# A change to a kernel

A Trainium2 kernel in Tile for eight cores. Each change is traced through the code before it is run; then its result is given, and at the end why.

## The inputs

From the reference program:

~~~python
D_MODEL = 1024
BATCH = 1
SEQ = 512
DEPTH = 2
N_A_LAYERS = DEPTH // 2
N_B_LAYERS = DEPTH - N_A_LAYERS
HG_EXPAND = 128
HG_HEADS = D_MODEL // HG_EXPAND
HG_DV = D_MODEL // HG_HEADS
HG_CHUNK = 32
ATT_HEAD_DIM = 64
ATT_Q_HEADS = D_MODEL // ATT_HEAD_DIM
ATT_KV_HEADS = 2
ATT_GROUP = ATT_Q_HEADS // ATT_KV_HEADS
WINDOW = 128
D_FF = 2816
CONV_WIDTH = 3
EPS = 1e-6
kernel_name = 'yoco_hgrn2_swa_sink_alibi_convffn'
F32 = jnp.float32
_drawn_inputs = setup_float32
def setup_float32(seed: int = 0) -> dict:
    key = jax.random.key(0)
    ks = jax.random.split(key, 18)
    D = D_MODEL
    HQD = ATT_Q_HEADS * ATT_HEAD_DIM
    KVD = ATT_KV_HEADS * ATT_HEAD_DIM
    def w(k, shape, fan_in):
        return jax.random.normal(k, shape, F32) * fan_in ** -0.5
    def gain(k, shape):
        return 1.0 + 0.02 * jax.random.normal(k, shape, F32)
    return {
        'x': jax.random.normal(ks[0], (BATCH, SEQ, D), F32),
        'hg_norm': gain(ks[1], (N_A_LAYERS, D)),
        'hg_w_in': w(ks[2], (N_A_LAYERS, D, 4 * D), D),
        'hg_lb_logits': 0.1 * jax.random.normal(ks[3], (N_A_LAYERS + 1, D), F32),
        'hg_out_norm': gain(ks[4], (N_A_LAYERS, HG_DV)),
        'hg_w_out': w(ks[5], (N_A_LAYERS, D, D), D),
        'kv_norm': gain(ks[6], (D,)),
        'w_kv': w(ks[7], (D, 2 * KVD), D),
        'attn_norm': gain(ks[8], (N_B_LAYERS, D)),
        'attn_w_q': w(ks[9], (N_B_LAYERS, D, HQD), D),
        'attn_sinks': 0.5 * jax.random.normal(ks[10], (N_B_LAYERS, ATT_Q_HEADS), F32),
        'attn_w_o': w(ks[11], (N_B_LAYERS, HQD, D), HQD),
        'ffn_norm': gain(ks[12], (DEPTH, D)),
        'ffn_w_up': w(ks[13], (DEPTH, D, 2 * D_FF), D),
        'ffn_conv_w': w(ks[14], (DEPTH, CONV_WIDTH, D_FF), CONV_WIDTH),
        'ffn_conv_b': 0.02 * jax.random.normal(ks[15], (DEPTH, D_FF), F32),
        'ffn_w_down': w(ks[16], (DEPTH, D_FF, D), D_FF),
        'final_norm': gain(ks[17], (D,)),
    }
def setup_float32(seed=0):
    import zlib
    import numpy as np
    out = dict(_drawn_inputs(seed))
    spreads = {}
    factors = {'hg_norm': 2.838,
     'hg_lb_logits': 6.956,
     'hg_out_norm': 4.387,
     'kv_norm': 8.0,
     'attn_norm': 8.0,
     'attn_sinks': 89.925,
     'ffn_norm': 3.058,
     'ffn_conv_b': 4.302,
     'final_norm': 23.687}
    for name, (base, spread) in spreads.items():
        noise = np.random.default_rng([zlib.crc32(name.encode()), seed]).standard_normal(out[name].shape)
        drawn = base * np.exp(spread * noise) if base else spread * noise
        out[name] = __import__('jax').numpy.asarray(drawn.astype(out[name].dtype))
    for name, factor in factors.items():
        out[name] = (out[name] * factor).astype(out[name].dtype)
    return out
def setup_inputs():
    return {k: jnp.asarray(v).astype(jnp.bfloat16) for k, v in setup_float32(0).items()}
~~~

## The kernel

This version passes the check below. Lines that stand in the diff are not repeated here, as marked.

~~~python
import math
from concourse import mybir
import concourse.bass as bass
from concourse.masks import make_identity
AF = mybir.ActivationFunctionType
ALU = mybir.AluOpType
AX = mybir.AxisListType
BF = mybir.dt.bfloat16
F32 = mybir.dt.float32
HF = mybir.dt.float16
I32 = mybir.dt.int32
P = 128
D = 1024
KD = 8
S = 512
NCH = 2
T = S // NCH
R = 8
TO = T // R
FF = 2816
FC = FF // R
JT = [(0, 128), (128, 128), (256, 96)]
EPS = 1e-6
HD = 64
GROUPS = [list(range(8))]
def input_shard_spec():
    all8 = ("core_a", "core_b", "hbm")
    return {
        "hg_lb_logits": (None, all8),
        "attn_w_q": (None, None, all8),
        "attn_sinks": (None, all8),
        "ffn_conv_w": (None, None, all8),
        "ffn_conv_b": (None, all8),
        "ffn_w_down": (None, all8, None),
    }
def kernel(tc, ins, outs):
    nc = tc.nc
    out = outs[0]
    V, A, G, PE = nc.vector, nc.scalar, nc.gpsimd, nc.tensor
    from contextlib import ExitStack
    with ExitStack() as es:
        wp = es.enter_context(tc.sbuf_pool(name="wp", bufs=1))
        xp = es.enter_context(tc.sbuf_pool(name="xp", bufs=1))
        kp = es.enter_context(tc.sbuf_pool(name="kp", bufs=2))
        pm = es.enter_context(tc.psum_pool(name="pm", bufs=1))
        def ps(tag, shape, dt=F32, bufs=2):
            return pm.tile(shape, dt, name=tag, tag=tag, bufs=bufs)
        def mm(dt=F32, n=512):
            return ps("mm", [P, n], dt, 4)
        def sm(shape, dt=F32):
            return ps("sm", shape, dt, 4)
        A.preload_act_table_set("natural_log_exp_and_others")
        slp = xp.tile([P, 16], F32, name="slp")
        for h in range(16):
            G.memset(slp[:, h:h + 1], -(2.0 ** (-(h + 1) / 2.0)))
        xt = [wp.tile([P, D], BF, name=f"xt{i}") for i in range(4)]
        stge = xp.tile([16, P], BF, name="stge")
        V.memset(stge[:], 0.0)
        stgl = xp.tile([48, P], BF, name="stgl")
        V.memset(stgl[:], 0.0)
        nc.scalar.dma_start(out=stge[0:8, :], in_=ins["hg_norm"][0].rearrange("(d p) -> d p", p=P))
        nc.scalar.dma_start(out=stge[8:10, :], in_=ins["hg_lb_logits"][:, :])
        nc.scalar.dma_start(out=stge[10:11, :], in_=ins["hg_out_norm"][:, :])
        for i in range(2):
# ... lines 65 to 75 stand in the diff
        nc.sync.dma_start(out=myslp[:], in_=slp[:, bass.ds(pid * 2, 2)])
        for r0, ap in ((0, ins["kv_norm"][:]), (8, ins["attn_norm"][0]), (16, ins["ffn_norm"][:, :].flatten()), (32, ins["final_norm"][:])):
            n = 16 if r0 == 16 else 8
            nc.sync.dma_start(out=stgl[r0:r0 + n, :], in_=ap.rearrange("(d p) -> d p", p=P))
        stgc = xp.tile([8, FC], BF, name="stgc")
        nc.sync.dma_start(out=stgc[0:6, :], in_=ins["ffn_conv_w"][:, :, :].rearrange("l k n -> (l k) n"))
        nc.sync.dma_start(out=stgc[6:8, :], in_=ins["ffn_conv_b"][:, :])
        sinkrow = xp.tile([P, 2], BF, name="sinkrow")
        nc.sync.dma_start(out=sinkrow[:], in_=ins["attn_sinks"][0:1, :].to_broadcast([P, 2]))
        wup = [wp.tile([P, KD, 2, FC], BF, name=f"wup{l}") for l in range(2)]
        wdn = [[wp.tile([P, D], BF, name=f"wdn0{j}") for j in range(3)]]
        def ld_up(l, g, k0, k1):
            return nc.sync.dma_start(out=wup[l][:, k0:k1, g, :], in_=ins["ffn_w_up"][l, k0 * P:k1 * P, bass.ds(pid * FC + g * FF, FC)].rearrange("(k p) n -> p k n", p=P))
        def ld_dn(l, j):
            o, n = JT[j]
            return nc.sync.dma_start(out=wdn[l][j][0:n, :], in_=ins["ffn_w_down"][l, o:o + n, :])
        def ld_sq(w, ap, k0, k1):
            return nc.sync.dma_start(out=w[:, k0:k1, :], in_=ap[k0 * P:k1 * P, :].rearrange("(k p) n -> p k n", p=P))
        wout = [wp.tile([P, D], BF, name=f"wout{k}") for k in range(KD)]
        for k in range(KD):
            nc.sync.dma_start(out=wout[k][:], in_=ins["hg_w_out"][0, k * P:(k + 1) * P, :])
        for g in range(2):
            ld_up(0, g, 0, 8)
        last = [ld_dn(0, j) for j in range(3)][1:]
        def chained(f):
            nonlocal last
            i = f()
            tc.add_manual_dep(i.ins, last[0].ins.name, mybir.DependencyInfo(mybir.DependencyClass.Sync, mybir.DependencyReason.DATA), reason="weight stream depth")
            last = [last[1], i]
        wq = wp.tile([P, KD, P], BF, name="wq")
        wkv = wp.tile([P, KD, 2, HD], BF, name="wkv")
        for k in range(0, 8, 4):
            chained(lambda: ld_sq(wq, ins["attn_w_q"][0], k, k + 4))
        for g in range(2):
            chained(lambda: nc.sync.dma_start(out=wkv[:, :, g, :], in_=ins["w_kv"][:, bass.ds((pid // 4) * HD + g * 128, HD)].rearrange("(k p) n -> p k n", p=P)))
        wo = [wp.tile([P, D], BF, name=f"wo{k}", tag=f"win{k}" if k < 4 else f"xt{k - 4}") for k in range(KD)]
        for k in range(KD):
            chained(lambda: nc.sync.dma_start(out=wo[k][:], in_=ins["attn_w_o"][0, k * P:(k + 1) * P, :]))
        for k in range(0, 8, 2):
            for g in range(2):
                chained(lambda: ld_up(1, g, k, k + 2))
        wdn.append([wp.tile([P, D], BF, name=f"wdn1{j}", tag=f"wout{j}") for j in range(3)])
        for j in range(3):
            chained(lambda: ld_dn(1, j))
        ident = xp.tile([P, P], BF, name="ident")
        make_identity(nc, ident[:])
        identh = xp.tile([P, P], HF, name="identh")
        V.tensor_copy(identh[:], ident[:])
        ones = xp.tile([P, P], BF, name="ones")
        V.memset(ones[:], 1.0)
        eps = xp.tile([P, 1], F32, name="eps")
        V.memset(eps[:], EPS)
        c40 = xp.tile([P, 1], F32, name="c40")
        V.memset(c40[:], 40.0)
        one = xp.tile([P, 1], F32, name="one")
        V.memset(one[:], 1.0)
        mask32 = xp.tile([P, T], F32, name="mask32")
        V.memset(mask32[:], 1.0)
        V.memset(mask32[:].rearrange("p (n t) -> p n t", t=32)[:, :, 0:1], 0.0)
        blk = xp.tile([P, 4, P], HF, name="blk")
        G.memset(blk[:], 1.0)
        G.affine_select(out=blk[:], in_=blk[:], pattern=[[-32, 4], [0, P]], compare_op=ALU.is_ge, fill=0.0, base=0, channel_multiplier=1)
        G.affine_select(out=blk[:], in_=blk[:], pattern=[[32, 4], [0, P]], compare_op=ALU.is_ge, fill=0.0, base=31, channel_multiplier=-1)
        cmask = xp.tile([P, 2, P], F32, name="cmask")
        G.memset(cmask[:], 1.0)
        G.affine_select(out=cmask[:], in_=cmask[:], pattern=[[0, 2], [1, P]], compare_op=ALU.is_ge, fill=0.0, base=0, channel_multiplier=-1)
        G.affine_select(out=cmask[:], in_=cmask[:], pattern=[[0, 2], [-32, 4], [0, 32]], compare_op=ALU.is_ge, fill=0.0, base=0, channel_multiplier=1)
        asb = [xp.tile([P, 2, P], HF, name=f"asb{c}") for c in range(NCH)]
        for c in range(NCH):
            G.memset(asb[c][:], 0.0)
        disti = xp.tile([P, 2 * P], I32, name="disti", tag="gate0")
        G.iota(disti[:], pattern=[[-1, 2 * P]], base=P, channel_multiplier=1)
        distf = xp.tile([P, 2 * P], F32, name="distf", tag="gate1")
        G.tensor_copy(distf[:], disti[:])
        bias = []
        for a in range(2):
            b = xp.tile([P, 2 * P], F32, name=f"bias{a}")
            G.tensor_scalar(b[:], distf[:], myslp[:, a:a + 1], None, op0=ALU.mult)
# ... lines 154 to 162 stand in the diff
        PE.transpose(pve[:], stge[:], ident[0:16, 0:16])
        vece = xp.tile([P, 16], F32, name="vece")
        V.tensor_copy(vece[:], pve[:])
        lbd = xp.tile([P, 1], F32, name="lbd")
# ... lines 167 to 173 stand in the diff
        V.tensor_scalar(nom[:], lb[:], 1.0, None, op0=ALU.subtract)
        QS = 128.0 ** -0.5
        onv = xp.tile([P, 1], F32, name="onv")
        V.tensor_scalar(onv[:], vece[:, 10:11], QS, None, op0=ALU.mult)
        CW = KD * TO
        def bufs(name, shape):
            return [xp.tile(shape, HF, name=f"{name}{c}") for c in range(NCH)]
# ... lines 181 to 187 stand in the diff
        def gather(dst, src, pat="R p f -> S p R f"):
            s = cc.sems[next(semi)]
            inc = cc.remote_dma_broadcast_einops(dst[:], src, remote_sem=s, repeat=pat)
            cc.wait_inc(s, inc, acquire=[dst[:]])
        def a2a(dst, src):
            s = cc.sems[next(semi)]
            inc = cc.remote_dma_broadcast_einops(dst[:], src, remote_sem=s, rearrange="R p S f -> S p R f")
            cc.wait_inc(s, inc, acquire=[dst[:]])
        def norm(c, gain, dst):
            h = hT[c]
            sq = kp.tile([P, KD, TO], BF, name="sq")
            A.activation(sq[:], h[:], AF.Square)
            ss = sm([P, TO])
            for d in range(KD):
                PE.matmul(ss[:], lhsT=ones[:], rhs=sq[:, d, :], start=d == 0, stop=d == KD - 1)
            src = h
            if gain is not None:
                hg = kp.tile([P, KD, TO], F32, name="hg", tag="ec")
                V.tensor_tensor(hg[:], h[:], vec[gain].unsqueeze(2).to_broadcast([P, KD, TO]), op=ALU.mult)
                src = hg
            l = kp.tile([P, TO], F32, name="nl")
            A.activation(l[:], ss[:], AF.Ln, scale=1.0 / D, bias=eps[:])
            y = kp.tile([P, TO], F32, name="ny")
            A.activation(y[:], l[:], AF.Exp, scale=-0.5)
            V.tensor_tensor(dst, src[:], y[:].unsqueeze(1).to_broadcast([P, KD, TO]), op=ALU.mult)
        def norm_gather(c, gain, dst):
            xn = kp.tile([P, KD, TO], HF, name="xn")
            norm(c, gain, xn[:])
            gather(dst, xn[:].rearrange("p d t -> p (d t)"))
        def rk(buf, k, r0=0, r1=R):
            return buf[:, r0:r1, k * TO:(k + 1) * TO]
        def proj_out(c, src, w):
            p = sm([P, KD, TO])
            for d in range(KD):
                for k in range(KD):
# ... lines 223 to 229 stand in the diff
                junk = kp.tile([P, D], BF, name="xjunk", tag="acw", bufs=3)
                if i == 0:
                    A.activation(junk[:], xi[:], AF.Square, accum_out=ss[:, 0:1])
                else:
                    V.scalar_tensor_tensor(junk[:], xi[:], 1.0, xi[:], op0=ALU.mult, op1=ALU.mult, accum_out=ss[:, 1:2])
            l = kp.tile([P, 2], F32, name="xl")
            A.activation(l[:], ss[:], AF.Ln, scale=1.0 / D, bias=eps[:])
            rs = kp.tile([P, 2], F32, name="xrs")
            A.activation(rs[:], l[:], AF.Exp, scale=-0.5)
            pts = [mm(HF, 4 * T) for _ in range(2)]
            for i in range(2):
                xh = kp.tile([P, D], HF, name="xh", tag="acw", bufs=3)
                V.tensor_scalar(xh[:], xt[2 * c + i][:], rs[:, i:i + 1], None, op0=ALU.mult)
                for d in range(KD):
                    o = (d % 4) * T + i * P
                    PE.transpose(pts[d // 4][:, o:o + P], xh[:, d * P:(d + 1) * P], identh[:])
# ... lines 246 to 271 stand in the diff
            pvt = sm([P, 2, P], HF)
            for i in range(2):
# ... lines 274 to 299 stand in the diff
            V.tensor_scalar(kk[:], tf[c][:], nom[:], om[:], op0=ALU.mult, op1=ALU.add)
            lf = kp.tile([P, T], F32, name="lf")
            A.activation(lf[:], fg[:], AF.Ln)
            cum = kp.tile([P, T], F32, name="cum")
            V.tensor_tensor_scan(cum[:], mask32[:], lf[:], 0.0, op0=ALU.mult, op1=ALU.add)
            c3 = cum[:].rearrange("p (n t) -> p n t", t=32)
            ec = kp.tile([P, T], F32, name="ec")
            A.activation(ec[:], cum[:], AF.Exp)
            e = kp.tile([P, T // 32, 32], F32, name="e")
            V.tensor_tensor(e[:], c3, c3[:, :, 15:16].to_broadcast([P, T // 32, 32]), op=ALU.subtract)
            e2 = kp.tile([P, T], F32, name="e2")
            V.tensor_scalar(e2[:], e[:].rearrange("p n t -> p (n t)"), 85.0, -85.0, op0=ALU.min, op1=ALU.max)
            eq = kp.tile([P, T], F32, name="eq")
            A.activation(eq[:], e2[:], AF.Exp)
            en = kp.tile([P, T], F32, name="en")
            A.activation(en[:], e2[:], AF.Exp, scale=-1.0)
            dl = kp.tile([P, T // 32, 32], F32, name="dl")
            V.tensor_tensor(dl[:], c3[:, :, 31:32].to_broadcast([P, T // 32, 32]), c3, op=ALU.subtract)
            ek = kp.tile([P, T], F32, name="ek")
            A.activation(ek[:], dl[:].rearrange("p n t -> p (n t)"), AF.Exp)
            qt = kp.tile([P, T], F32, name="qt")
            V.tensor_tensor(qt[:], qp[c][:], eq[:], op=ALU.mult)
            kt = kp.tile([P, T], F32, name="kt")
            V.tensor_tensor(kt[:], kk[:], en[:], op=ALU.mult)
            kh = kp.tile([P, T], HF, name="kh")
            V.tensor_tensor(kh[:], kk[:], ek[:], op=ALU.mult)
            qh = kp.tile([P, T], HF, name="qh")
            V.tensor_tensor(qh[:], qp[c][:], ec[:], op=ALU.mult)
            pa = sm([P, 2, P])
            for i in range(2):
                PE.matmul(pa[:, i, :], lhsT=kt[:, i * P:(i + 1) * P], rhs=qt[:, i * P:(i + 1) * P], start=True, stop=True)
            V.copy_predicated(asb[c][:], cmask[:].bitcast(I32), pa[:])
            pk = sm([P, 2, P], HF)
            for i in range(2):
                PE.transpose(pk[:, i, :], kh[:, i * P:(i + 1) * P], identh[:])
            khT = kp.tile([P, 2, P], HF, name="khT")
            A.activation(khT[:], pk[:], AF.Copy)
            po = sm([P, 2, P])
            for i in range(2):
                vbk = kp.tile([P, 4, P], HF, name="vbk")
                G.tensor_tensor(vbk[:], blk[:], vb[c][:, i, :].unsqueeze(1).to_broadcast([P, 4, P]), op=ALU.mult)
                pkv = mm()
                PE.matmul(pkv[:], lhsT=khT[:, i, :], rhs=vbk[:].rearrange("p j n -> p (j n)"), start=True, stop=True)
                PE.matmul(po[:, i, :], lhsT=vb[c][:, i, :], rhs=asb[c][:, i, :], start=True, stop=False)
                for j in range(4):
                    n = c * 8 + i * 4 + j
                    col = i * P + j * 32
                    if n > 0:
                        PE.matmul(po[:, i, j * 32:(j + 1) * 32], lhsT=Sb[:], rhs=qh[:, col:col + 32], start=False, stop=j == 3)
                    if n < 15:
                        Sn = kp.tile([P, P], F32, name="Sf", bufs=3)
                        if n == 0:
                            V.tensor_copy(Sn[:], pkv[:, 0:P])
                        else:
# ... lines 354 to 360 stand in the diff
            PE.matmul(pss[:], lhsT=ones[:], rhs=so[:], start=True, stop=True)
            lr = kp.tile([P, T], F32, name="lr", tag="dl")
            A.activation(lr[:], pss[:], AF.Ln, scale=QS * QS / P, bias=eps[:])
            rr = kp.tile([P, T], F32, name="rr", tag="ek")
            A.activation(rr[:], lr[:], AF.Exp, scale=-0.5)
            gr = kp.tile([P, T], F32, name="gr", tag="cum")
            V.tensor_tensor(gr[:], rr[:], tg[c][:], op=ALU.mult)
# ... lines 368 to 373 stand in the diff
        def ffn(l, x_of, rx):
            gate = []
            for j, (o, n) in enumerate(JT):
                t = xp.tile([P, 2 + S], F32, name=f"gate{l}{j}", tag=f"gate{j}")
                V.memset(t[:, 0:2], 0.0)
                gate.append(t)
            acts = [[None] * 3 for _ in range(NCH)]
            def up(c, j):
                o, n = JT[j]
                p = mm()
                for g in range(2):
                    for k in range(KD):
# ... lines 386 to 412 stand in the diff
                            PE.matmul(p[:, dd * T:(dd + 1) * T], lhsT=wdn[l][j][0:n, d * P:(d + 1) * P], rhs=acts[c][j][0:n, :], start=j == 0, stop=j == 2)
                    src = p[:].rearrange("p (d r t) -> p d r t", d=2, r=R)
                    dst = part[:, :, 2 * dp:2 * dp + 2, :].rearrange("p r d t -> p d r t")
                    if dp % 2 == 0:
                        A.activation(dst, src, AF.Copy)
                    else:
                        V.tensor_copy(dst, src)
                a2a(rx[c], part[:].rearrange("p r d t -> p r (d t)"))
            def fold(c):
                p = sm([P, KD, TO])
# ... lines 423 to 437 stand in the diff
        G.tensor_tensor(wqs[:], wq[:], vec["at"].unsqueeze(2).to_broadcast([P, KD, P]), op=ALU.mult)
        wkvs = wp.tile([P, KD, 2 * HD], HF, name="wkvs")
        G.tensor_tensor(wkvs[:], wkv[:].rearrange("p k g n -> p k (g n)"), vec["kv"].unsqueeze(2).to_broadcast([P, KD, 2 * HD]), op=ALU.mult)
        for c in ffn(0, xg[1], prx[0]):
# ... lines 442 to 513 stand in the diff
        for c in range(NCH):
            proj_out(c, orx[1][c], wo)
            norm_gather(c, "f1", xg[3][c])
# ... lines 517 to 526 stand in the diff
~~~

## The check

Each version is built for the chip and then run in the instruction-level simulator with its race detector on. The run must end, and the outputs must be finite and agree with the reference within bounds. A version can fail by a data race, a semaphore race, a deadlock, NaN or inf, wrong values, a read of memory that it has not written, or a refusal by the build. The simulator fills memory that was never written with NaN and refuses most reads of bytes that still belong to an earlier tile. Tile gives a tile its slot at its first write; tiles of one tag take their slots in the order in which the code first writes them, while other ready work may be reordered; a deadlock over slots is found when the kernel is built. The race detector takes semaphore waits and drains, with what follows from them, as order. Queue order serves between TensorE's matmuls and transposes, except in the row-tile case below; on another engine it does not order a compute instruction's write after an earlier compute instruction's read, whatever the distance. It also counts as data races, when nothing orders them, two engines on one PSUM bank and 32-partition quadrant, reads included; two matmuls from different row tiles of one tiling mode into one bank and quadrant; and two Pool instructions in which different Q7 cores both read or both write the same 16 partitions, the cores being counted from each operand's start partition. A wait on an engine's compute instruction covers its earlier compute instructions. Most reads of SBUF or PSUM bytes last written under another tensor's name are refused, padding included.

## Change 1, to the kernel above

~~~diff
--- before.py
+++ after.py
@@ -65,11 +65,15 @@
             nc.sync.dma_start(out=xt[i][:], in_=ins["x"][0, i * P:(i + 1) * P, :])
         pid = nc.sync.partition_id()
         win = [wp.tile([P, KD, P], BF, name=f"win{i}") for i in range(4)]
-        for i in (1, 0, 3, 2):
+        def ld_win(i):
             nc.sync.dma_start(out=win[i][:], in_=ins["hg_w_in"][0, :, bass.ds(pid * P + i * D, P)].rearrange("(k p) n -> p k n", p=P))
+        ld_win(1)
+        ld_win(0)
         for i in range(2, 4):
             nc.sync.dma_start(out=xt[i][:], in_=ins["x"][0, i * P:(i + 1) * P, :])
-        xo = [xp.tile([TO, D], BF, name=f"xo{c}") for c in range(NCH)]
+        ld_win(2)
+        ld_win(3)
+        xo = [xp.tile([TO, D], BF, name=f"xo{c}", tag=f"xoo{c}") for c in range(NCH)]
         for c in range(NCH):
             nc.sync.dma_start(out=xo[c][:], in_=ins["x"][0, bass.ds(pid * TO + c * T, TO), :])
         myslp = xp.tile([P, 2], F32, name="myslp")
@@ -154,9 +158,8 @@
             G.affine_select(out=b[:], in_=b[:], pattern=[[-1, 2 * P]], compare_op=ALU.is_ge, fill=-1e30, base=P, channel_multiplier=1)
             G.affine_select(out=b[:], in_=b[:], pattern=[[1, 2 * P]], compare_op=ALU.is_ge, fill=-1e30, base=-1, channel_multiplier=-1)
             bias.append(b)
-        def sigmoid(dst, src, tmp, n=P):
-            A.activation(tmp, src, AF.Relu, bias=c40[0:n])
-            A.activation(tmp, tmp, AF.Exp, scale=-1.0, bias=c40[0:n])
+        def sig_of(dst, m, tmp, n=P):
+            A.activation(tmp, m, AF.Exp, scale=-1.0)
             A.activation(tmp, tmp, AF.Ln, bias=one[0:n])
             A.activation(dst, tmp, AF.Exp, scale=-1.0)
         pve = sm([P, 16], BF)
@@ -167,7 +170,8 @@
         V.tensor_sub(lbd[:], vece[:, 8:9], vece[:, 9:10])
         lbt = xp.tile([P, 1], F32, name="lbt")
         lb = xp.tile([P, 1], F32, name="lb")
-        sigmoid(lb[:], lbd[:], lbt[:])
+        V.tensor_scalar(lbd[:], lbd[:], -40.0, None, op0=ALU.max)
+        sig_of(lb[:], lbd[:], lbt[:])
         om = xp.tile([P, 1], F32, name="om")
         V.tensor_scalar(om[:], lb[:], -1.0, 1.0, op0=ALU.mult, op1=ALU.add)
         nom = xp.tile([P, 1], F32, name="nom")
@@ -181,7 +185,7 @@
         xg = [None] + [bufs(f"xg{s}", [P, R, CW]) for s in range(1, 4)]
         orx = [bufs(f"orx{s}", [P, R, TO]) for s in range(2)]
         prx = [bufs(f"prx{s}", [P, R, CW]) for s in range(2)]
-        grx = [nc.dram_tensor(f"grx{c}", [T, D], BF) for c in range(NCH)]
+        grx = [xp.tile([P, R, 2 * P], BF, name=f"grx{c}", tag=f"xo{c}") for c in range(NCH)]
         allrx = [b for grp in (xg[1:] + orx + prx + [grx]) for b in grp]
         cc = es.enter_context(tc.collective(replica_groups=GROUPS, shared_outs=[b[:] for b in allrx], sems=16))
         semi = iter(range(16))
@@ -223,7 +227,7 @@
                     PE.matmul(p[:, d, :], lhsT=w[k][:, d * P:(d + 1) * P], rhs=src[:, k, :], start=k == 0, stop=k == KD - 1)
             V.tensor_tensor(hT[c][:], hT[c][:], p[:], op=ALU.add)
         xg0 = [xp.tile([P, KD, T], HF, name=f"xg0{c}") for c in range(NCH)]
-        for c in range(NCH):
+        def x_norm(c):
             ss = kp.tile([P, 2], F32, name="xss")
             for i in range(2):
                 xi = xt[2 * c + i]
@@ -246,26 +250,26 @@
             V.tensor_tensor(xg0[c][:, 0:4, :], pts[0][:].rearrange("p (d t) -> p d t", d=4), vece[:, 0:4].unsqueeze(2).to_broadcast([P, 4, T]), op=ALU.mult)
             for d in range(4):
                 A.activation(xg0[c][:, 4 + d, :], pts[1][:, d * T:(d + 1) * T], AF.Copy, scale=vece[:, 4 + d:5 + d])
-        tf, tg, vb, qp = [], [], [], []
-        for c in range(NCH):
+        tf, tg, vb, qp = {}, {}, {}, {}
+        def project(c):
             def proj(i):
                 p = mm()
                 for k in range(KD):
                     PE.matmul(p[:, 0:T], lhsT=win[i][:, k, :], rhs=xg0[c][:, k, :], start=k == 0, stop=k == KD - 1)
                 return p
-            p = proj(1)
-            t = xp.tile([P, T], F32, name=f"tf{c}")
-            tmp = kp.tile([P, T], F32, name="sgt")
-            sigmoid(t[:], p[:, 0:T], tmp[:])
-            tf.append(t)
-            for i, lst in ((0, qp), (3, tg)):
+            def gate(i, dst):
                 p = proj(i)
-                t = kp.tile([P, T], F32, name="sgq", tag="eq")
+                m = kp.tile([P, T], F32, name="sgm")
+                V.tensor_scalar(m[:], p[:, 0:T], -40.0, None, op0=ALU.max)
                 tmp = kp.tile([P, T], F32, name="sgt")
-                sigmoid(t[:], p[:, 0:T], tmp[:])
-                t2 = xp.tile([P, T], F32, name=f"qg{i}{c}")
-                V.tensor_tensor(t2[:], t[:], p[:, 0:T], op=ALU.mult)
-                lst.append(t2)
+                sig_of(dst, m[:], tmp[:])
+                return m
+            tf[c] = xp.tile([P, T], F32, name=f"tf{c}")
+            gate(1, tf[c][:])
+            qp[c] = xp.tile([P, T], F32, name=f"qp{c}")
+            t = kp.tile([P, T], F32, name="sgq", tag="eq")
+            m = gate(0, t[:])
+            V.tensor_tensor(qp[c][:], t[:], m[:], op=ALU.mult)
             p = proj(2)
             vf = kp.tile([P, T], HF, name="vf")
             A.activation(vf[:], p[:, 0:T], AF.Copy)
@@ -274,26 +278,19 @@
                 PE.transpose(pvt[:, i, :], vf[:, i * P:(i + 1) * P], identh[:])
             t = xp.tile([P, 2, P], HF, name=f"vb{c}")
             V.tensor_copy(t[:], pvt[:])
-            vb.append(t)
-        hT = [xp.tile([P, KD, TO], F32, name=f"hT{c}") for c in range(NCH)]
-        for c in range(NCH):
-            p = sm([P, KD, TO], BF)
-            for d in range(KD):
-                PE.transpose(p[:, d, :], xo[c][:, d * P:(d + 1) * P], ident[0:TO, 0:TO])
-            V.tensor_copy(hT[c][:], p[:])
-        vec = {}
-        pvl = sm([P, 72], BF)
-        PE.transpose(pvl[:, 0:48], stgl[:], ident[0:48, 0:48])
-        for j, (o, n) in enumerate(JT):
-            PE.transpose(pvl[0:n, 48 + 8 * j:56 + 8 * j], stgc[:, o:o + n], ident[0:8, 0:8])
-        vecl = xp.tile([P, 72], F32, name="vecl")
-        V.tensor_copy(vecl[:, 0:64], pvl[:, 0:64])
-        V.tensor_copy(vecl[0:96, 64:72], pvl[0:96, 64:72])
-        for i, nm in enumerate(("kv", "at", "f0", "f1", "fin")):
-            vec[nm] = vecl[:, 8 * i:8 * i + 8]
+            vb[c] = t
+            tg[c] = xp.tile([P, T], F32, name=f"tg{c}")
+            t = kp.tile([P, T], F32, name="sgq", tag="eq")
+            m = gate(3, t[:])
+            G.tensor_tensor(tg[c][:], t[:], m[:], op=ALU.mult)
         Sf = None
         Sb = None
-        for c in range(NCH):
+        x_norm(0)
+        project(0)
+        x_norm(1)
+        for c in range(NCH):
+            if c == 1:
+                project(1)
             fg = kp.tile([P, T], F32, name="fg")
             V.tensor_scalar(fg[:], tf[c][:], om[:], lb[:], op0=ALU.mult, op1=ALU.add)
             kk = kp.tile([P, T], F32, name="kk")
@@ -354,7 +351,7 @@
                             V.scalar_tensor_tensor(Sn[:], Sf[:], ec[:, col + 31:col + 32], pkv[:, j * P:(j + 1) * P], op0=ALU.mult, op1=ALU.add)
                         Sf = Sn
                         Sb = kp.tile([P, P], HF, name="Sb", bufs=3)
-                        A.activation(Sb[:], Sn[:], AF.Copy)
+                        G.tensor_copy(Sb[:], Sn[:])
             so = kp.tile([P, T], BF, name="so")
             A.activation(so[:], po[:].rearrange("p i n -> p (i n)"), AF.Square)
             pss = sm([P, T])
@@ -368,6 +365,22 @@
             og = kp.tile([P, T], HF, name="og")
             V.scalar_tensor_tensor(og[:], po[:].rearrange("p i n -> p (i n)"), onv[:], gr[:], op0=ALU.mult, op1=ALU.mult)
             a2a(orx[0][c], og[:].rearrange("p (r t) -> p r t", r=R))
+        hT = [xp.tile([P, KD, TO], F32, name=f"hT{c}") for c in range(NCH)]
+        for c in range(NCH):
+            p = sm([P, KD, TO], BF)
+            for d in range(KD):
+                PE.transpose(p[:, d, :], xo[c][:, d * P:(d + 1) * P], ident[0:TO, 0:TO])
+            V.tensor_copy(hT[c][:], p[:])
+        vec = {}
+        pvl = sm([P, 72], BF)
+        PE.transpose(pvl[:, 0:48], stgl[:], ident[0:48, 0:48])
+        for j, (o, n) in enumerate(JT):
+            PE.transpose(pvl[0:n, 48 + 8 * j:56 + 8 * j], stgc[:, o:o + n], ident[0:8, 0:8])
+        vecl = xp.tile([P, 72], F32, name="vecl")
+        V.tensor_copy(vecl[:, 0:64], pvl[:, 0:64])
+        V.tensor_copy(vecl[0:96, 64:72], pvl[0:96, 64:72])
+        for i, nm in enumerate(("kv", "at", "f0", "f1", "fin")):
+            vec[nm] = vecl[:, 8 * i:8 * i + 8]
         for c in range(NCH):
             proj_out(c, orx[0][c], wout)
             norm_gather(c, "f0", xg[1][c])
@@ -386,27 +399,29 @@
                         PE.matmul(p[0:n, g * T:(g + 1) * T].rearrange("p (r t) -> p r t", r=R), lhsT=wup[l][:, k, g, o:o + n], rhs=rk(x_of[c], k), start=k == 0, stop=k == KD - 1)
                 gt = gate[j]
                 s0 = c * T
-                A.activation(gt[0:n, 2 + s0:2 + s0 + T], p[0:n, 0:T], AF.Copy)
                 w = lambda i: vecl[0:n, 48 + 8 * j + 3 * l + i:48 + 8 * j + 3 * l + i + 1]
                 b = vecl[0:n, 48 + 8 * j + 6 + l:48 + 8 * j + 7 + l]
                 c1 = kp.tile([P, T], F32, name="c1", tag="fg")
-                V.tensor_scalar(c1[0:n, :], gt[0:n, s0:s0 + T], w(0), b, op0=ALU.mult, op1=ALU.add)
+                A.activation(c1[0:n, :], p[0:n, 0:T], AF.Identity, scale=w(2), bias=b)
+                V.tensor_copy(gt[0:n, 2 + s0:2 + s0 + T], p[0:n, 0:T])
                 c2 = kp.tile([P, T], F32, name="c2", tag="kk")
                 V.scalar_tensor_tensor(c2[0:n, :], gt[0:n, s0 + 1:s0 + 1 + T], w(1), c1[0:n, :], op0=ALU.mult, op1=ALU.add)
                 c3 = kp.tile([P, T], F32, name="c3", tag="lf")
-                V.scalar_tensor_tensor(c3[0:n, :], gt[0:n, s0 + 2:s0 + 2 + T], w(2), c2[0:n, :], op0=ALU.mult, op1=ALU.add)
+                V.scalar_tensor_tensor(c3[0:n, :], gt[0:n, s0:s0 + T], w(0), c2[0:n, :], op0=ALU.mult, op1=ALU.add)
+                m = kp.tile([P, T], F32, name="sgm")
+                V.tensor_scalar(m[0:n, :], c3[0:n, :], -40.0, None, op0=ALU.max)
                 tmp = kp.tile([P, T], F32, name="sgt")
                 sg = kp.tile([P, T], F32, name="sg", tag="e")
-                sigmoid(sg[0:n, :], c3[0:n, :], tmp[0:n, :], n)
+                sig_of(sg[0:n, :], m[0:n, :], tmp[0:n, :], n)
                 u = kp.tile([P, T], F32, name="u", tag="e2")
-                V.tensor_tensor(u[0:n, :], sg[0:n, :], c3[0:n, :], op=ALU.mult)
+                V.tensor_tensor(u[0:n, :], sg[0:n, :], m[0:n, :], op=ALU.mult)
                 ac = kp.tile([P, T], HF, name=f"ac{j}")
                 V.tensor_tensor(ac[0:n, :], u[0:n, :], p[0:n, T:2 * T], op=ALU.mult)
                 acts[c][j] = ac
             def down(c):
                 part = xp.tile([P, R, KD, TO], HF, name="part", tag=f"xg0{c}")
                 for dp in range(KD // 2):
-                    p = mm()
+                    p = sm([P, 512])
                     for dd in range(2):
                         d = dp * 2 + dd
                         for j, (o, n) in enumerate(JT):
@@ -423,15 +438,13 @@
                 for r in range(R):
                     PE.matmul(p[:].rearrange("p d t -> p (d t)"), lhsT=identh[:], rhs=rx[c][:, r, :], start=r == 0, stop=r == R - 1)
                 V.tensor_tensor(hT[c][:], hT[c][:], p[:], op=ALU.add)
-            for j in range(3):
-                up(0, j)
-            up(1, 0)
+            for c in range(NCH):
+                for j in range(3):
+                    up(c, j)
             down(0)
-            up(1, 1)
-            up(1, 2)
+            down(1)
             fold(0)
             yield 0
-            down(1)
             fold(1)
             yield 1
         wqs = wp.tile([P, KD, P], HF, name="wqs")
@@ -442,72 +455,63 @@
             norm_gather(c, None, xg[2][c])
         kT = xp.tile([P, S + P], HF, name="kT")
         vtok = xp.tile([P, 4, HD], HF, name="vtok")
-        sfull = [xp.tile([P, 2, 2 * P + 1], F32, name=f"sf{a}") for a in range(2)]
-        for a in range(2):
-            V.tensor_copy(sfull[a][:, :, 2 * P:2 * P + 1], sinkrow[:, a:a + 1].unsqueeze(1).to_broadcast([P, 2, 1]))
-        for c in range(NCH):
+        nsink = xp.tile([P, 2], F32, name="nsink")
+        V.tensor_scalar(nsink[:], sinkrow[:], -1.0, None, op0=ALU.mult)
+        for c in range(NCH):
+            p = mm()
+            for k in range(KD):
+                PE.matmul(p[:, 0:T].rearrange("p (r t) -> p r t", r=R), lhsT=wqs[:, k, :], rhs=rk(xg[2][c], k), start=k == 0, stop=k == KD - 1)
+            qT = kp.tile([P, T], HF, name="qT")
+            A.activation(qT[:], p[:, 0:T], AF.Copy, scale=HD ** -0.5)
             p = mm()
             for k in range(KD):
                 PE.matmul(p[:, 0:T].rearrange("p (r t) -> p r t", r=R), lhsT=wkvs[:, k, :], rhs=rk(xg[2][c], k), start=k == 0, stop=k == KD - 1)
             V.tensor_copy(kT[0:HD, P + c * T:P + (c + 1) * T], p[0:HD, 0:T])
             A.activation(kT[HD:P, P + c * T:P + (c + 1) * T], p[0:HD, 0:T], AF.Copy)
             vT = kp.tile([P, T], HF, name="vT")
-            A.activation(vT[HD:P, :], p[HD:P, 0:T], AF.Copy)
-            pv2 = sm([P, 2, HD], HF)
-            for i in range(2):
-                PE.transpose(pv2[:, i, :], vT[HD:P, i * P:(i + 1) * P], identh[HD:P, HD:P])
-            V.tensor_copy(vtok[:, 2 * c:2 * c + 2, :], pv2[:])
-            p = mm()
-            for k in range(KD):
-                PE.matmul(p[:, 0:T].rearrange("p (r t) -> p r t", r=R), lhsT=wqs[:, k, :], rhs=rk(xg[2][c], k), start=k == 0, stop=k == KD - 1)
-            qT = kp.tile([P, T], HF, name="qT")
-            A.activation(qT[:], p[:, 0:T], AF.Copy, scale=HD ** -0.5)
-            pT = [None, None]
+            V.tensor_copy(vT[HD:P, :], p[HD:P, 0:T])
+            units = [(i, a) for i in range(2) for a in range(2)]
+            scs = {}
             for a in range(2):
-                psc = sm([P, 2, 2 * P])
-                lo = P if c == 0 else 0
+                psc = mm()
                 for i in range(2):
                     b = 2 * c + i
                     k0 = P if b == 0 else 0
-                    PE.matmul(psc[:, i, k0:2 * P], lhsT=qT[HD * a:HD * (a + 1), i * P:(i + 1) * P], rhs=kT[HD * a:HD * (a + 1), b * P + k0:(b + 2) * P], start=True, stop=True)
-                sf = sfull[a]
-                if c == 0:
-                    V.memset(sf[:, 0, 0:P], -1e30)
-                    V.tensor_tensor(sf[:, 0, P:2 * P], psc[:, 0, P:2 * P], bias[a][:, P:2 * P], op=ALU.add)
-                    V.tensor_tensor(sf[:, 1, 0:2 * P], psc[:, 1, :], bias[a][:], op=ALU.add)
+                    PE.matmul(psc[:, i * 2 * P + k0:(i + 1) * 2 * P], lhsT=qT[HD * a:HD * (a + 1), i * P:(i + 1) * P], rhs=kT[HD * a:HD * (a + 1), b * P + k0:(b + 2) * P], start=True, stop=True)
+                scs[a] = psc
+            pv2 = sm([P, 2, HD], HF)
+            for i in range(2):
+                PE.transpose(pv2[:, i, :], vT[HD:P, i * P:(i + 1) * P], identh[HD:P, HD:P])
+            V.tensor_copy(vtok[:, 2 * c:2 * c + 2, :], pv2[:])
+            nm = kp.tile([P, 4], F32, name="nm")
+            rs = kp.tile([P, 4], F32, name="rs")
+            es_ = kp.tile([P, 4], F32, name="es")
+            rd = kp.tile([P, 4], F32, name="rd")
+            po = sm([P, 2, P])
+            for i, a in units:
+                u = 2 * i + a
+                b = 2 * c + i
+                k0 = P if b == 0 else 0
+                sf = kp.tile([P, 2 * P], F32, name="sf", bufs=4)
+                V.tensor_tensor_reduce(sf[:, k0:], scs[a][:, i * 2 * P + k0:(i + 1) * 2 * P], bias[a][:, k0:], -1.0, nsink[:, a:a + 1], ALU.add, ALU.min, nm[:, u:u + 1])
+                ex = kp.tile([P, 2 * P], HF, name="ex", bufs=4)
+                A.activation(ex[:, k0:], sf[:, k0:], AF.Exp, scale=-1.0, bias=nm[:, u:u + 1], accum_out=rs[:, u:u + 1])
+                A.activation(es_[:, u:u + 1], sinkrow[:, a:a + 1], AF.Exp, bias=nm[:, u:u + 1])
+                V.tensor_tensor(rs[:, u:u + 1], rs[:, u:u + 1], es_[:, u:u + 1], op=ALU.add)
+                V.reciprocal(rd[:, u:u + 1], rs[:, u:u + 1])
+                dg = kp.tile([P, P], HF, name="dg", bufs=4)
+                V.tensor_scalar(dg[:], identh[:], rd[:, u:u + 1], None, op0=ALU.mult)
+                kbs = [1] if b == 0 else [0, 1]
+                pt = sm([P, 2, P])
+                for kb in kbs:
+                    PE.matmul(pt[:, kb, :], lhsT=ex[:, kb * P:(kb + 1) * P], rhs=dg[:], start=True, stop=True)
+                pts = kp.tile([P, 2, P], HF, name="pts", bufs=4)
+                if a == 0:
+                    A.activation(pts[:, kbs[0]:, :], pt[:, kbs[0]:, :], AF.Copy)
                 else:
-                    V.tensor_tensor(sf[:, :, 0:2 * P], psc[:], bias[a][:].unsqueeze(1).to_broadcast([P, 2, 2 * P]), op=ALU.add)
-                nm = kp.tile([P, 2], F32, name="nm")
-                V.tensor_reduce(nm[:], sf[:], axis=AX.X, op=ALU.max, negate=True)
-                rs = kp.tile([P, 2], F32, name="rs")
-                ex = kp.tile([P, 2, 2 * P + 1], F32, name="ex", tag="acw", bufs=3)
-                for i in range(2):
-                    A.activation(ex[:, i, :], sf[:, i, :], AF.Exp, bias=nm[:, i:i + 1], accum_out=rs[:, i:i + 1])
-                rd = kp.tile([P, 2], F32, name="rd")
-                V.reciprocal(rd[:], rs[:])
-                pr = kp.tile([P, 2, 2 * P], HF, name="pr", tag="vbk")
-                for i in range(2):
-                    V.tensor_scalar(pr[:, i, :], ex[:, i, 0:2 * P], rd[:, i:i + 1], None, op0=ALU.mult)
-                pt = sm([P, 2, 2, P], HF)
-                for i in range(2):
-                    for kb in range(2):
-                        if 2 * c + i == 0 and kb == 0:
-                            continue
-                        PE.transpose(pt[:, i, kb, :], pr[:, i, kb * P:(kb + 1) * P], identh[:])
-                pts = kp.tile([P, 2, 2, P], HF, name=f"pts{a}", tag=("qt", "kt")[a])
-                if c == 0:
-                    A.activation(pts[:, 0, 1, :], pt[:, 0, 1, :], AF.Copy)
-                    A.activation(pts[:, 1, :, :], pt[:, 1, :, :], AF.Copy)
-                else:
-                    A.activation(pts[:], pt[:], AF.Copy)
-                pT[a] = pts
-            po = sm([P, 2, P])
-            for a in range(2):
-                for i in range(2):
-                    b = 2 * c + i
-                    kbs = [1] if b == 0 else [0, 1]
-                    for kb in kbs:
-                        PE.matmul(po[HD * a:HD * (a + 1), i, :], lhsT=vtok[:, b - 1 + kb, :], rhs=pT[a][:, i, kb, :], start=kb == kbs[0], stop=kb == 1)
+                    V.tensor_copy(pts[:, kbs[0]:, :], pt[:, kbs[0]:, :])
+                for kb in kbs:
+                    PE.matmul(po[HD * a:HD * (a + 1), i, :], lhsT=vtok[:, b - 1 + kb, :], rhs=pts[:, kb, :], start=kb == kbs[0], stop=kb == 1)
             oa = kp.tile([P, T], HF, name="oa")
             V.tensor_copy(oa[:], po[:].rearrange("p i n -> p (i n)"))
             a2a(orx[1][c], oa[:].rearrange("p (r t) -> p r t", r=R))
@@ -517,10 +521,13 @@
         for c in ffn(1, xg[3], prx[1]):
             yn = kp.tile([P, KD, TO], BF, name="yn")
             norm(c, "fin", yn[:])
-            p = sm([TO, D], BF)
+            p = sm([P, 2 * P], BF)
             for d in range(KD):
-                PE.transpose(p[:, d * P:(d + 1) * P], yn[:, d, :], ident[:])
-            y = kp.tile([TO, D], BF, name="y", tag="acw", bufs=3)
+                q = d // 2
+                PE.transpose(p[q * TO:(q + 1) * TO, (d % 2) * P:(d % 2 + 1) * P], yn[:, d, :], ident[:])
+            y = kp.tile([P, 2 * P], BF, name="y")
             V.tensor_copy(y[:], p[:])
-            gather(grx[c], y[:], "R t f -> S (R t) f")
-            nc.sync.dma_start(out=out[0, c * T:(c + 1) * T, :], in_=grx[c][:])
+            gather(grx[c], y[:])
+            for q in range(4):
+                eng = nc.sync if q % 2 == 0 else nc.scalar
+                eng.dma_start(out=out[0, c * T:(c + 1) * T, q * 2 * P:(q + 1) * 2 * P].rearrange("(r t) f -> t r f", r=R), in_=grx[c][q * TO:(q + 1) * TO, :, :])
~~~

### Trace

1. Hunks in order.
- Loads: `win` order becomes 1, 0, xt2, xt3, 2, 3; `xo` moves to tag `xoo{c}`.
- `sigmoid` becomes `sig_of` on an input clamped at -40; `lbd` is clamped in place.
- `grx` moves from DRAM to `xp` tiles `[P, R, 2 * P]` BF, tag `xo{c}`.
- `x_norm`/`project` become functions; project(1) runs inside the chunk loop; new tag `sgm`; `tg` and `Sb` move to Pool.
- The `hT`/`vec` block moves after the chunk loop.
- FFN: conv taps reordered, `down` takes PSUM tag `sm`, the up/down/fold order changes.
- Attention: `sfull` is removed; `nsink`, `sf`, `ex`, `dg`, `pts` and `es` are new or have new shapes.
- Output: `y` becomes [128, 256] with its own tag; output DMAs go on two queues.

2. Loads. The `ld_win` calls cover 1, 0, 2, 3 once each. `wo` takes tags `win0..3` and `xt0..3`; the last win readers are in project(1), the last xt readers in x_norm(1), and neither needs a later weight. Hence `wo` waits on work that does not wait on it.

3. Sigmoid. exp(-m) with m >= -40 is at most 2.4e17; Ln(1+that) is about 40 and the last Exp gives 4e-18. No inf. Multiplying by m instead of x differs only below -40, where both products are near zero.

4. Pool operands. `G.tensor_tensor(tg[c][:], t[:], m[:]...)` and `G.tensor_copy(Sb[:], Sn[:])` read SBUF only. The Trainium skill's PSUM page bars GpSimd from PSUM; `m` is the Vector copy of `p`, so that is respected.

5. Moved reads. `vec` and `hT` are first read in `proj_out`/`norm_gather`, now after their new place. `vece`, used in x_norm, stays early. project(1) fills `tf[1]`, `qp[1]`, `vb[1]`, `tg[1]` before chunk 1's first read. The chunk needs `sm` tiles pa, pk, po, pss: four slots.

6. FFN values. c1 = w2*p + b from PSUM, c2 adds w1*gt[s0+1], c3 adds w0*gt[s0]. With gt holding two leading zeros, these are taps t, t-1, t-2. For c=1, s0=256 reads columns 256 and 257 written by c=0. The `ac{j}` tags have 2 slots for 2 chunks, so both chunks can precede `down(0)`. `part` tags `xg00`/`xg01` are separate. `down` uses one 2 KiB bank with two sequential groups, dd=0 finished before dd=1 starts.

7. Attention values. With scale -1, `sf` = -(s+bias) and `nm` = min(-sink, min sf) = -max. Then exp(-sf+nm) = exp(s-max); the sink term is exp(sink+nm). Masked entries have sf=1e30 and give 0. The sum is at least about 1, so `rd` is finite. Does b=0 read unwritten halves? k0=128: psc, `sf` and `ex` use 128:256; `kbs=[1]`, `pt[:,1]`, `pts[:,1:]`. Every read matches a write.
`pt[k,q]` = ex[q,k]*rd[q] from the diagonal `dg`: the normalised transpose.

8. Attention banks. psc for a=0 contracts rows 0-63 and for a=1 rows 64-127, but each has its own `mm` tile and thus bank. `po` for a=0 covers quadrants 0-1, a=1 quadrants 2-3, with K=128. Between i=0 and i=1 of one a, a new start clears bits only, after the earlier group is complete. `po` holds one `sm` slot, leaving three for `pt`. This closes.

9. Output. d=0..7 gives q=0..3; rows q*32+t, columns (d%2)*128+p, so the feature is q*256+column. `gather` gives grx[p,R,f]; the DMA maps t r f to row r*32+t. Four writes to disjoint columns. `grx` no longer shares `xo`'s bytes, so a remote write cannot meet a local read of `xo`.

10. Is there SBUF space? All three pools stay open, so tags add up. wp: xt 8192, win 8192, wup 22528, wdn0 6144, wout 16384, wq/wkv/wqs/wkvs 8192: 69632 B.

11. xp, at 32 B padding: constants and staging (slp 64, stge 256, stgl 256, myslp 32, stgc 704, sinkrow 32, three identities/ones 768, eps/c40/one 96) 2208; mask32, blk, cmask, asb 4096; gates 6240; bias 2048; vece and six columns 256; xoo 4096; xg 24576; orx 2048; prx 16384; grx 8192; xg0 8192; tf/qp/tg 6144; vb 1024; hT 2048; vecl, kT, vtok, nsink 2112. Sum 89664 B.

12. kp: sq 1024, ec 2048, nl+ny 512, xn 1024, x statistics 192, acw 6144, sgm/sgt/eq 6144, vf 1024, eleven F32 [P,256] tags (fg kk lf cum e e2 en dl ek qt kt) 22528, kh+qh 2048, khT 1024, vbk 2048, Sf 1536, Sb 768, so+og 2048, ac 3072, qT+vT 2048, four statistics tags 256, sf 4096, ex 2048, dg 1024, pts 2048, oa, yn, y 3072. Sum 67776 B.

13. Total 227072 B, 221.75 KiB. The Trainium skill's SBUF page gives 224 KiB active but about 208 KiB (212992 B) after the DMA-descriptor scratch. The excess is 14080 B.
Does the old version fit by the same count? Take away grx 8192, sgm 2048, sf 4096, ex 2048, dg 1024, pts 2048, y 1024 and about 160 of small tiles; add two sfull at 2080 and acw growth of 96: about 210700 B, under 212992 by about 2 KiB. The count agrees with the passing code.

14. Does any tag sharing cut the excess? `part` is already on `xg0`, `c1`/`c2`/`c3`/`sg`/`u` on recurrence tags, `wo` on `win` and `xt` tags and `wdn1` on `wout` tags; all are counted once. The old `ex`, `pr`, `pts` and `y` borrowed acw, vbk, qt and kt; the new ones have tags of their own. Omitted lines could only add tiles or leave the total.

15. Weighing. Values, banks and slot order close. The one fault is space: 14 KiB over the 208 KiB budget, though 2 KiB under the raw 224 KiB, so it rests on the scratch being reserved in this build. It would be met first, at allocation. The forecast is that the build refuses for lack of SBUF.

Verdict before the run: the build refuses it (chance of passing: 37 in 100).

### Result

The version was refused by the build.

~~~text
ValueError: Not enough space for pool "kp" with 66.1875 kb per partition, max_allocated=0 in MemoryType.SB. There was 52.28125 kb per partition left
Pool allocated at kernel.py:51
~~~

## Trying a fix

Step 13 found it: the message's 66.1875 kb for kp against 52.28125 kb left is 14240 B short, near the trace's 14080 B. Step 14 named the unshared tiles. Idle two-slot tags can hold the new sf, ex, dg, pts, sgm and y, plus qT, vT and oa, without moving shared buffers.

~~~diff
--- before.py
+++ after.py
@@ -260,5 +260,5 @@
             def gate(i, dst):
                 p = proj(i)
-                m = kp.tile([P, T], F32, name="sgm")
+                m = kp.tile([P, T], F32, name="sgm", tag="ek")
                 V.tensor_scalar(m[:], p[:, 0:T], -40.0, None, op0=ALU.max)
                 tmp = kp.tile([P, T], F32, name="sgt")
@@ -409,5 +409,5 @@
                 c3 = kp.tile([P, T], F32, name="c3", tag="lf")
                 V.scalar_tensor_tensor(c3[0:n, :], gt[0:n, s0:s0 + T], w(0), c2[0:n, :], op0=ALU.mult, op1=ALU.add)
-                m = kp.tile([P, T], F32, name="sgm")
+                m = kp.tile([P, T], F32, name="sgm", tag="ek")
                 V.tensor_scalar(m[0:n, :], c3[0:n, :], -40.0, None, op0=ALU.max)
                 tmp = kp.tile([P, T], F32, name="sgt")
@@ -462,5 +462,5 @@
             for k in range(KD):
                 PE.matmul(p[:, 0:T].rearrange("p (r t) -> p r t", r=R), lhsT=wqs[:, k, :], rhs=rk(xg[2][c], k), start=k == 0, stop=k == KD - 1)
-            qT = kp.tile([P, T], HF, name="qT")
+            qT = kp.tile([P, T], HF, name="qT", tag="vf")
             A.activation(qT[:], p[:, 0:T], AF.Copy, scale=HD ** -0.5)
             p = mm()
@@ -469,5 +469,5 @@
             V.tensor_copy(kT[0:HD, P + c * T:P + (c + 1) * T], p[0:HD, 0:T])
             A.activation(kT[HD:P, P + c * T:P + (c + 1) * T], p[0:HD, 0:T], AF.Copy)
-            vT = kp.tile([P, T], HF, name="vT")
+            vT = kp.tile([P, T], HF, name="vT", tag="so")
             V.tensor_copy(vT[HD:P, :], p[HD:P, 0:T])
             units = [(i, a) for i in range(2) for a in range(2)]
@@ -493,12 +493,12 @@
                 b = 2 * c + i
                 k0 = P if b == 0 else 0
-                sf = kp.tile([P, 2 * P], F32, name="sf", bufs=4)
+                sf = kp.tile([P, 2 * P], F32, name="sf", tag=("qt", "kt")[a])
                 V.tensor_tensor_reduce(sf[:, k0:], scs[a][:, i * 2 * P + k0:(i + 1) * 2 * P], bias[a][:, k0:], -1.0, nsink[:, a:a + 1], ALU.add, ALU.min, nm[:, u:u + 1])
-                ex = kp.tile([P, 2 * P], HF, name="ex", bufs=4)
+                ex = kp.tile([P, 2 * P], HF, name="ex", tag=("en", "e2")[a])
                 A.activation(ex[:, k0:], sf[:, k0:], AF.Exp, scale=-1.0, bias=nm[:, u:u + 1], accum_out=rs[:, u:u + 1])
                 A.activation(es_[:, u:u + 1], sinkrow[:, a:a + 1], AF.Exp, bias=nm[:, u:u + 1])
                 V.tensor_tensor(rs[:, u:u + 1], rs[:, u:u + 1], es_[:, u:u + 1], op=ALU.add)
                 V.reciprocal(rd[:, u:u + 1], rs[:, u:u + 1])
-                dg = kp.tile([P, P], HF, name="dg", bufs=4)
+                dg = kp.tile([P, P], HF, name="dg", tag=("kh", "qh")[a])
                 V.tensor_scalar(dg[:], identh[:], rd[:, u:u + 1], None, op0=ALU.mult)
                 kbs = [1] if b == 0 else [0, 1]
@@ -506,5 +506,5 @@
                 for kb in kbs:
                     PE.matmul(pt[:, kb, :], lhsT=ex[:, kb * P:(kb + 1) * P], rhs=dg[:], start=True, stop=True)
-                pts = kp.tile([P, 2, P], HF, name="pts", bufs=4)
+                pts = kp.tile([P, 2, P], HF, name="pts", tag=("cum", "dl")[a])
                 if a == 0:
                     A.activation(pts[:, kbs[0]:, :], pt[:, kbs[0]:, :], AF.Copy)
@@ -513,5 +513,5 @@
                 for kb in kbs:
                     PE.matmul(po[HD * a:HD * (a + 1), i, :], lhsT=vtok[:, b - 1 + kb, :], rhs=pts[:, kb, :], start=kb == kbs[0], stop=kb == 1)
-            oa = kp.tile([P, T], HF, name="oa")
+            oa = kp.tile([P, T], HF, name="oa", tag="og")
             V.tensor_copy(oa[:], po[:].rearrange("p i n -> p (i n)"))
             a2a(orx[1][c], oa[:].rearrange("p (r t) -> p r t", r=R))
@@ -526,5 +526,5 @@
                 q = d // 2
                 PE.transpose(p[q * TO:(q + 1) * TO, (d % 2) * P:(d % 2 + 1) * P], yn[:, d, :], ident[:])
-            y = kp.tile([P, 2 * P], BF, name="y")
+            y = kp.tile([P, 2 * P], BF, name="y", tag="acw", bufs=3)
             V.tensor_copy(y[:], p[:])
             gather(grx[c], y[:])
~~~

The six new tags give back 12288 B and qT, vT and oa another 3072 B, so kp should need 51.1875 kb of the 52.28125 kb left. In code order each borrowed slot's earlier tile has had its last access before the next first write, so no slot cycle arises, and each read covers bytes the new tile wrote. The first run never reached the simulator, so a hidden race or a wrong value is the main risk. Chance of passing: 80 in 100.

The patched version passed the check.

The pass bears out the space count: 15360 B return to "kp". It was not run on a chip. The patch cures the fault and keeps the change, giving up slots free of recurrence and FFN tiles; `yn` has the size of a "khT" slot and could have saved 1024 B more; that was not tried. "Idle two-slot tags" is false for `y`: "acw" has three slots. "Step 14 named the unshared tiles" holds for `ex`, `pts` and `y`, not for `sf`, `dg` or `sgm`. No single hunk is proven.

## Why change 1 failed

The pools stay open together, so each tag's slots count for the whole kernel, idle or not, and the last pool must fit in what the others leave. The limit is the build's; the roughly 208 KiB usable on the Trainium skill's SBUF page agrees with it. Before the change `grx` was a DRAM tensor and took no SBUF; `xg1` to `xg3`, `orx` and `prx` already did. As tiles its two buffers add 8192 B to "xp". The tags `sf`, `ex`, `dg`, `pts`, `sgm` and `y` add 12288 B to "kp", and `nsink` and `es` add 96 B. Removing `sfull` and the larger old `ex` on "acw" gives back only 4256 B.

On a chip. The build refuses this version, so no program exists and nothing reaches a chip.

The trace in hindsight. The forecast was right. Steps 10 to 13 decided it: step 12's total is exactly what the build asked for. Step 13, "The excess is 14080 B": the build's shortage is 160 B more than the printed "wp" and "xp" tiles and a 208 KiB budget explain. Step 13, "about 160 of small tiles": `nsink` 32 plus the `es` tag 64 makes 96; the old total is then 210752 B, still under 212992. Step 9, "`grx` no longer shares `xo`'s bytes": before the change `grx` was a DRAM tensor and shared nothing. Step 14's remark on omitted lines had nothing to apply to: every gap marked in the listing stands in the diff. The result settles step 15's doubt whether the scratch is reserved. The values, banks and slots argued in steps 2 to 9 could not be run in the refused version; the patched version, with other tags for some tiles, passed the check.

To carry over. When a change adds or enlarges SBUF tiles, for example by moving a DRAM buffer into SBUF or by giving tiles that borrowed a tag tags of their own, add up every pool in bytes, slots included, against about 208 KiB per partition.
